# A change to a kernel

A Trainium2 kernel in raw Bass. Each change is traced through the code before it is run; then its result is given, and at the end why.

## The inputs

From the reference program:

~~~python
D_MODEL = 1024
BATCH = 1
SEQ = 256
DEPTH = 2
D_SSM = D_MODEL // 2
SSM_GROUP = 16
SSM_GROUPS = D_SSM // SSM_GROUP
SSM_STATE = 64
DT_MIN = 1e-3
DT_MAX = 1e-1
D_ATTN = D_MODEL - D_SSM
HEAD_DIM = 64
N_HEADS = D_ATTN // HEAD_DIM
MOBA_BLOCK = 256
MOBA_TOPK = 3
Q_CHUNK = 32
REL_BUCKETS = 32
REL_MAX_DIST = 128
CONV_WIDTH = 31
D_CONV = D_MODEL
FFN_HIDDEN = 2816
FFN_CONV_WIDTH = 3
N_EVEN = (DEPTH + 1) // 2
N_ODD = DEPTH // 2
EPS = 1e-6
_first_inputs = first_inputs
_narrow_inputs = first_inputs
GRID_W = 64
CTX_LEN = 256
N_MIXERS = 2
N_MLA = (DEPTH + 1) // 2
N_HYENA = DEPTH // 2
MLA_HEADS = 16
QK_NOPE = 64
QK_ROPE = 32
QK_DIM = QK_NOPE + QK_ROPE
V_HEAD = 64
Q_LORA = 512
KV_LORA = 256
ROPE_THETA = 10000.0
Q_BLOCK = 128
HY_BANDS = 16
HY_POS_DIM = 1 + 2 * HY_BANDS
HY_FILTER_HIDDEN = 64
HY_DECAY_SLOW = math.log(100.0) / 1.5
HY_DECAY_FAST = math.log(100.0) / 0.3
HY_FILTER_INIT = 0.02
D_FF = 2816
F32 = jnp.float32
_drawn_inputs = setup_inputs
def setup_inputs(seed=0):
    out = dict(first_inputs(seed))
    for name, value in second_inputs(seed + 1).items():
        if name != "x":
            out[name + "_2"] = value
    return out
def setup_inputs(seed=0):
    import zlib
    import numpy as np
    out = dict(_drawn_inputs(seed))
    spreads = {}
    factors = {'ctx_2': 8.0,
     'c_ctx_2': 8.0,
     'mod_b_2': 8.0,
     'norm_mix_g_2': 8.0,
     'norm_ffn_g_2': 22.964,
     'mla_w_dq_2': 8.0,
     'mla_g_q_2': 8.0,
     'mla_w_uq_2': 8.0,
     'mla_w_dkv_2': 6.514,
     'mla_g_kv_2': 8.0,
     'mla_w_uk_2': 8.0,
     'mla_w_uv_2': 6.418,
     'mla_w_o_2': 6.906,
     'hy_b_in_2': 8.0,
     'hy_conv_b_2': 8.0,
     'hy_f_b1_2': 4.041,
     'hy_f_freq1_2': 8.0,
     'hy_f_b2_2': 3.249,
     'hy_f_freq2_2': 8.0,
     'hy_decay_2': 4.539,
     'hy_b_out_2': 64.0,
     'ffn_conv_b_2': 61.019}
    for name, (base, spread) in spreads.items():
        noise = np.random.default_rng([zlib.crc32(name.encode()), seed]).standard_normal(out[name].shape)
        drawn = base * np.exp(spread * noise) if base else spread * noise
        out[name] = jnp.asarray(drawn.astype(out[name].dtype))
    for name, factor in factors.items():
        out[name] = (out[name] * factor).astype(out[name].dtype)
    return out
~~~

## The kernel

This version passes the check below. Parts that the changes do not touch are left out, as marked.

~~~python
import math
from contextlib import ExitStack
import numpy as np
import concourse.bass as bass
from concourse import mybir
F32 = mybir.dt.float32
F32R = mybir.dt.float32r
BF16 = mybir.dt.bfloat16
ALU = mybir.AluOpType
ACT = mybir.ActivationFunctionType
AX_X = mybir.AxisListType.X
P = 128
T = 256
D = 1024
DT = D // P
F = 2816
FT = F // P
# ... lines 18 to 27 left out
NOPE, ROPE, VH = 64, 32, 64
# ... lines 29 to 51 left out
def consts():
    t = np.arange(T)
    ident = np.eye(P, dtype=np.float32)
    half = ROPE // 2
# ... lines 56 to 98 left out
def weight_chunks(w):
# ... lines 100 to 105 left out
    for name, n in STREAM:
        if name.startswith("ffn"):
            f = ffn[int(name[3])]
            for part, c in ffn_order():
                yield tiled(f[part][256 * c:256 * c + 256]) if part == "down" else columns_of(f[part], c, 256)
            continue
        for c in range(n):
            if name == "glu":
                yield tiled(w["ssm_glu_w"][0])
            elif name == "cm_in":
                yield columns_of(w["cm_w_in"][0], (c % 2) * 4 + c // 2, 256)
            elif name == "dkv":
                yield tiled((dkv[:, :KVL], rotary)[c])
            elif name == "uq":
                yield tiled((uq[:, 8 * c:8 * c + 8, :NOPE] if c < 2 else uq[:, :, NOPE:]).reshape(QL, 512))
            elif name == "ukv":
                yield tiled(w[("mla_w_uk_2", "mla_w_uv_2")[c]][0])
            elif name == "hy_in":
                yield columns_of(w["hy_w_in_2"][0], HY[c], 256)
            else:
                key = {"ab_in": "ab_w_in", "ab_out": "ab_w_out", "cm_out": "cm_w_out", "dq": "mla_w_dq_2", "mla_out": "mla_w_o_2",
                       "hy_out": "hy_w_out_2"}[name]
                yield columns_of(w[key][0], c, 256)
# ... lines 129 to 155 left out
        self.sem, self.n = sem, 0
# ... lines 157 to 160 left out
def build(nc, A, out):
    with ExitStack() as ctx:
        def sb(name, shape, dt=F32):
            return ctx.enter_context(nc.sbuf_tensor(name, shape, dt))
        names = {}
        def sem(name):
            if name not in names:
                names[name] = ctx.enter_context(nc.semaphore(name))
            return names[name]
        raw = [sb(f"raw{i}", [P, CHUNK]) for i in range(SLOTS)]
# ... lines 171 to 177 stand in the diff
        par = sb("par", [P, PAR_ROWS])
        mod = sb("mod", [P, 5, 48])
        silu_c = sb("silu_c", [P, 24])
        gains = sb("gains", [P, 2, DT])
        std, rstd = sb("std", [P, T]), sb("rstd", [P, T])
        ident = sb("ident_sb", [P, P])
        ones = sb("ones", [P, P])
        zeros = sb("zeros", [P, 512], BF16)
        eps = sb("eps", [P, 1])
        ARENA = 20992
        arena = sb("arena", [P, ARENA])
        def at(off, *shape):
            n = int(np.prod(shape))
            assert off + n <= ARENA, (off, shape)
            v = arena[:, off:off + n]
            if len(shape) == 2:
                v = v.rearrange("p (a b) -> p a b", a=shape[0])
            if len(shape) == 3:
                v = v.rearrange("p (a b c) -> p a b c", a=shape[0], b=shape[1])
            return v
        HALF = DT // 2 * MOD_COLS
        START_SLOTS = 3
        mod_acc = [at(START_SLOTS * HALF + i * 2 * MOD_COLS, 2, MOD_COLS) for i in range(3)]
# ... lines 201 to 206 stand in the diff
        u_t, q_t, k_t = (at(4 * T * i, UT, T) for i in range(3))
        v_tok = at(3 * 4 * T, 2, HEADS * HD)
        PREP = 4 * 4 * T
# ... lines 210 to 221 left out
        padded = at(FREE, DT, T + TAPS - 1)
        sig = at(FREE + DT * (T + TAPS - 1), 2, T)
        mean = at(FREE + DT * (T + TAPS - 1) + 512, T)
# ... lines 225 to 236 left out
        ctx_t = at(FREE + 2048, DT, T)
# ... lines 238 to 253 left out
        hy_cols = sb("hy_cols", [P, 6])
        cols_ = sb("cols", [P, 23, 16])
        small = sb("small", [P, 32])
        g1b = sb("g1b", [P, DT])
        hy_window = hf[:].rearrange("p (a b) c -> p a (b c)", a=2)
        hy_fwd, hy_bwd = at(15360, D), at(16384, D)
        hy_tmp = at(11264 + 2 * T, T)[0:HY_HID, :]
        def mla_s(h, t):
            return hf[:].rearrange("p (a t b) c -> p a t (b c)", a=2, t=2)[:, h % 2, t, :]
        def mla_p(h):
# ... lines 264 to 270 stand in the diff
        Q = {}
        def chunks(name, n):
            Q[name] = sum(k for _, k in stream)
            stream.append((name, n))
        for _name, _count in STREAM:
            chunks(_name, _count)
        LAST_FFN = 3
# ... lines 278 to 280 left out
        hi_done, lo_done, chunk_done = sem("hi_done"), sem("lo_done"), sem("chunk_done")
# ... lines 282 to 285 left out
        for m in range(2 * 4 * MOD_BLOCKS):
# ... lines 287 to 289 left out
            two = late or stage == 3
            buf, landed = ((late_mod_w if late else mla_mod_w, mla_mod_landed) if two else (mod_w, mod_landed))
            key = (two, j % n)
# ... lines 293 to 300 left out
        def ffn_columns(f):
            if f < 2:
                return Q[f"ffn{f}"], [COL["ffn_dw_w"] + (3 * f + t) * FT for t in range(3)], None, COL["ffn_dw_b"] + f * FT, None
            w, b = COL["ffn_conv_w_2"] + (f - 2) * 6 * FT, COL["ffn_conv_b_2"] + (f - 2) * 2 * FT
            return Q[f"ffn{f}"], [w + 2 * t * FT + FT for t in range(3)], [w + 2 * t * FT for t in range(3)], b + FT, b
        def steps_before(f, s):
            return not isinstance(s, int) or f + s > 0
        block = ctx.enter_context(nc.Block())
        def column(name, k=0):
            return lambda t, n=1: par[:, COL[name] + 8 * k + t:COL[name] + 8 * k + t + n]
        def norm_of(src, g, l=None, sh=0, kt=DT, width=D, parts=(h_hi, h_lo)):
            return dict(src=src, kt=kt, width=width, g=g, l=l, sh=sh, parts=parts)
        q_parts = (h_hi[:, 0:QL // P, :], h_lo[:, 0:QL // P, :])
# ... lines 314 to 339 left out
        def _(sp):
            def load(q, i=None):
                s = q % SLOTS
                more = 0 if i is None else 6 * i
                if q >= SLOTS:
                    sp.wait_ge(hi_done, q - SLOTS + 1 + more)
                    sp.wait_ge(lo_done, q - SLOTS + 1 + more)
                src = A["stream"][bass.ds(q + more, 1)].rearrange("o p n -> (o p) n")
                sp.dma_start(raw[s][:], src).then_inc(raw_landed[s], 16)
            def load_mod(m, i=None):
                more = 0 if i is None else 6 * i
                buf, landed, _, n = MOD_HALF[m]
                if m >= n:
                    sp.wait_ge(sem("mod_used"), m - n + 1 + more)
                src = A["mod_stream"][bass.ds(m + more, 1)].rearrange("o p (k n) -> (o p) k n", k=DT // 2)
                sp.dma_start(buf, src).then_inc(landed, 16)
# ... lines 356 to 414 left out
            for name in ("dq", "dkv"):
                load_plain(name)
                if name == "dq":
                    sp.wait_ge(sem("mod_used"), 2 * MB[4])
                    sp.dma_start(ctx_t, A["ctx_t"].rearrange("p (k t) -> p k t", k=DT)).then_inc(sem("ctx_landed"), 16)
                    for n, dst in (("rope_cos", rope_cos), ("rope_sin", rope_sin), ("turn", turn_w)):
                        sp.dma_start(dst, A[n]).then_inc(sem("rope_landed"), 16)
# ... lines 422 to 434 left out
            for n, dst in (("dft", dft), ("idft", idft)):
                sp.dma_start(dst, A[n].rearrange("p (a b t) -> p a b t", a=2, b=2)).then_inc(sem("hy_landed"), 16)
# ... lines 437 to 449 left out
        def _(pool):
# ... lines 451 to 475 left out
            for j in range(ST):
# ... lines 477 to 485 left out
                nc.gpsimd.tensor_tensor(s_[:, 1, :], back_a[:, 1, :], back_b[:, 0, :], ALU.add).then_inc(sem("state_ready"), 1)
# ... lines 487 to 490 left out
        def _(act):
            nxt = [0]
            def hi(q, i=None):
                s = q % SLOTS
                act.wait_ge(raw_landed[s], LANDED[q] + (0 if i is None else 32 * i))
                if q >= SLOTS:
                    act.wait_ge(chunk_done, q - SLOTS + 1 + (0 if i is None else 6 * i))
                nc.scalar.activation(w_hi[s][:], raw[s][:], ACT.Copy).then_inc(hi_done, 1)
# ... lines 499 to 502 left out
            def square(n, p):
                nc.scalar.activation(tiles_of(sq, p), tiles_of(NORMS[n]["src"], p), ACT.Square).then_inc(sem("sq_ready"), 1)
# ... lines 505 to 556 left out
            for c in range(8):
                q = Q["ab_in"] + c
                act.wait_ge(chunk_done, q + 1)
                src = bank[4 + (FILL["ab_in"] + c) % 2][:].rearrange("p (a b) -> p a b", a=2)
                if c < 6:
                    dst = (u_t, q_t, k_t)[c // 2][:, (c % 2) * 2:(c % 2) * 2 + 2, :]
                else:
                    dst = v_tok[:, :, (c - 6) * 256:(c - 5) * 256]
# ... lines 565 to 567 left out
                nc.scalar.activation(dst, src, ACT.Copy).then_inc(bank_free, 1)
                hi_upto(q + 3)
            pT = [hf[:, 4 + 2 * i:6 + 2 * i, :] for i in range(2)]
            for h in range(HEADS):
# ... lines 572 to 578 left out
                nc.scalar.activation(pT[h % 2], bank[6][:].rearrange("p (a b) -> p a b", a=2), ACT.Copy).then_inc(sem("probs_t"), 1)
                act.wait_ge(sem("head_done"), h + 1)
                r = 64 * (h % 2)
                nc.scalar.activation(q_t[r:r + 64, h // 2, :], bank[7][r:r + 64, 0:T], ACT.Copy).then_inc(sem("att_out"), 1)
            act.wait_ge(sem("att_out"), HEADS)
            for p in range(2):
                nc.scalar.activation(tiles_of(h_hi, 2 + p), tiles_of(q_t, p), ACT.Copy).then_inc(sem("part_hi"), 1)
            for n in range(UT):
                act.wait_ge(sem("y_ready"), n + 1)
                nc.scalar.activation(y_ssm[:, n, :], y_ssm[:, n, :], ACT.Gelu_apprx_tanh).then_inc(sem("gelu_done"), 1)
                if n % 2:
                    act.wait_ge(sem("gelu_done"), n + 1)
                    nc.scalar.activation(tiles_of(a_hi, n // 2), tiles_of(y_ssm, n // 2), ACT.Copy).then_inc(sem("part_hi"), 1)
            q = Q["glu"]
            act.wait_ge(chunk_done, q + 1)
            for n in range(UT):
                c0 = COL["ssm_glu_b"] + n
                ins = nc.scalar.activation(u_t[:, n, :], half(4 + n // 2, n % 2), ACT.Sigmoid, bias=par[:, c0:c0 + 1])
                if n % 2:
                    ins.then_inc(bank_free, 1)
            for p in range(2):
                act.wait_ge(sem("ssm_out"), p + 1)
                nc.scalar.activation(tiles_of(h_hi, p), tiles_of(u_t, p), ACT.Copy).then_inc(sem("part_hi"), 1)
            hi_upto(q + 3)
            projection_norm("ab_out", 1)
            def filter_hidden(n):
                act.wait_ge(sem("hy_angle"), n + 1)
                nc.scalar.activation(hid[n], angle[0], ACT.Sin).then_inc(sem("hy_hid"), 1)
            def ffn(f):
                last, two = f == LAST_FFN, f >= 2
                q0, wb, wu, bb, bu_ = ffn_columns(f)
                center = 1 if two else 2
                done = f * (FT // 2)
                def step(s, q, i=None):
# ... lines 613 to 630 stand in the diff
                    act.wait_ge(sem("conv_done"), steps + 1)
                    nc.scalar.activation(gate_s, gate_c, ACT.Silu).then_inc(sem("silu_ready"), 1)
                    yield
                    act.wait_ge(sem("act_ready"), steps + 1)
                    nc.scalar.activation(slot_hi(q), act_f, ACT.Copy)\
                        .then_inc(sem("act_hi"), 1)
                    yield
                def slot_hi(q):
                    k = 2 * (((q - q0 + 1) // 3) % 2)
                    return a_hi[:, k:k + 2, :]
                def run(s, q, nq, i=None):
# ... lines 642 to 647 stand in the diff
                next(g)
                hi(q0 + 3)
# ... lines 650 to 657 stand in the diff
                    turns = 5
                with act.Fori(0, turns) as i:
                    run(2 * i + 1, q0 + 2, q0 + 5, i)
# ... lines 661 to 667 left out
            for p in range(4):
                q, fill = Q["cm_in"] + 2 * p, FILL["cm_in"] + 2 * p
                hi_upto(q + 3)
                act.wait_ge(chunk_done, q + 2)
                if p:
                    act.wait_ge(bank_free, fill)
                for e in range(2):
                    c0 = COL["cm_b_in"] + DT + 2 * p + e
                    ins = nc.scalar.activation(sig[:, e, :], half(4 + (fill + 1) % 2, e), ACT.Sigmoid, bias=par[:, c0:c0 + 1])
                ins.then_inc(sem("sig_ready"), 1)
                hi_upto(q + 4)
                for e in range(2):
                    for t in range(PE_TAPS):
# ... lines 681 to 683 left out
                        nc.scalar.activation(diag[n], ident[:], ACT.Copy, scale=par[:, c0:c0 + 1]).then_inc(sem("diag_ready"), 1)
# ... lines 685 to 701 left out
            def evacuate(name, n, dst):
                fill = FILL[name] + n
                nc.scalar.activation(dst, bank[4 + fill % 2][:].rearrange("p (a b) -> p a b", a=2), ACT.Copy).then_inc(bank_free, 1)
# ... lines 705 to 709 left out
            for c in range(2):
                act.wait_ge(chunk_done, Q["dq"] + c + 1)
# ... lines 712 to 716 left out
            act.wait_ge(chunk_done, Q["dkv"] + 1)
# ... lines 718 to 721 left out
            act.wait_ge(chunk_done, Q["dkv"] + 2)
# ... lines 723 to 738 left out
            for c in range(3):
                act.wait_ge(chunk_done, Q["uq"] + c + 1)
# ... lines 741 to 751 left out
            def kv_ready(n):
                if n % 8 == 7:
                    act.wait_ge(chunk_done, Q["ukv"] + n // 8 + 1)
# ... lines 755 to 780 left out
            def mla_result(h):
                act.wait_ge(sem("mla_head"), h + 1)
                r = 64 * (h % 2)
                nc.scalar.activation(q_head[r:r + 64, h - h % 2, :], bank[7][r:r + 64, 0:T], ACT.Copy).then_inc(sem("mla_out"), 1)
                if h % 4 == 3:
                    act.wait_ge(sem("mla_out"), h + 1)
                    nc.scalar.activation(tiles_of(h_hi, h // 4), attended(h // 4), ACT.Copy).then_inc(sem("part_hi"), 1)
            mla_exp(0)
            for h in range(MH):
                for t in range(2):
                    k = 8 * (h % 2) + 4 * t
                    act.wait_ge(sem("mla_recip"), 2 * h + t + 1)
                    ins = nc.scalar.activation(mla_s(h, t), mla_s(h, t), ACT.Copy, scale=small[:, k + 3:k + 4])
# ... lines 794 to 799 left out
                for e in range(2):
                    ins = nc.scalar.activation(mla_p(h)[:, 2 * e:2 * e + 2, :], bank[4 + e][:].rearrange("p (a b) -> p a b", a=2), ACT.Copy)
                ins.then_inc(sem("mla_probs_t"), 1)
                if h:
                    mla_result(h - 1)
            mla_result(MH - 1)
            projection_norm("mla_out", 11)
# ... lines 807 to 812 stand in the diff
                if j >= 2:
                    act.wait_ge(sem("hy_conv"), j - 1)
                for e in range(2):
                    c0 = COL["hy_b_in_2"] + 2 * c + e
                    ins = nc.scalar.activation(z_b[j % 2][:, e, :], half(4 + fill % 2, e), ACT.Identity, bias=par[:, c0:c0 + 1])
# ... lines 818 to 826 left out
                if j in HY_FILTER:
                    n = HY_FILTER.index(j)
                    act.wait_ge(sem("filter_done"), n + 1)
                    for part, dst in enumerate((f_re, f_im)):
                        for ft in range(2):
                            ins = nc.scalar.activation(dst[:, ft, 512 * n:512 * n + 512], bank[2 * part + ft][:], ACT.Copy)
                    ins.then_inc(sem("filter_ready"), 1)
                if j in HY_TURN:
                    n = HY_TURN.index(j)
                    act.wait_ge(sem("v_turned"), n + 1)
                    nc.scalar.activation(hy_v[:, :, 256 * n:256 * n + 256], bank[6 + n % 2][:].rearrange("p (a b) -> p a b", a=2), ACT.Copy)\
                        .then_inc(sem("hy_v_ready"), 1)
            for p in range(4):
                act.wait_ge(sem("hy_y_ready"), p + 1)
                nc.scalar.activation(tiles_of(h_hi, p), z_c[:, DT + 2 * p:DT + 2 * p + 2, :], ACT.Copy).then_inc(sem("part_hi"), 1)
# ... lines 842 to 845 left out
        def _(dve):
            chain = Count(sem("dve_chain"))
# ... lines 848 to 850 left out
            def lo(q, i=None):
                s = q % SLOTS
                dve.wait_ge(hi_done, q + 1 + (0 if i is None else 6 * i))
# ... lines 854 to 861 left out
            def mod_block(b, c0, i=None, merge=False):
                per = 0 if i is None else i
# ... lines 864 to 888 left out
                if merge:
                    chain_wait(last[1])
                    nc.vector.tensor_tensor(acc[:, 0, :], acc[:, 0, :], acc[:, 1, :], ALU.add).then_inc(sem("mod_used"), 1)
            more = [0]
            def chain_wait(n):
                dve.wait_ge(chain.sem, n + more[0])
# ... lines 895 to 902 left out
            def reduce_angle(dst, src, tmp):
                two_pi = 2 * np.pi
                hi_ = 6.28125
# ... lines 906 to 975 left out
                        ins = nc.vector.scalar_tensor_tensor(hf[:, k, :], v["src"][:, k, :], gain(k), rstd[:], ALU.mult, ALU.mult)
# ... lines 977 to 1021 left out
            def y_out(n):
                c0 = COL["ssm_d"] + n
                dve.wait_ge(sem("ssm_y_done"), 4 * n + 4)
                nc.vector.scalar_tensor_tensor(y_ssm[:, n, :], u_t[:, n, :], par[:, c0:c0 + 1], bank[4 + n % 2][:, 0:T],
                                               ALU.mult, ALU.add).then_inc(sem("y_ready"), 1)
            def head(h):
# ... lines 1028 to 1034 left out
                nc.vector.scalar_tensor_tensor(s, bank[3][:].rearrange("p (a b) -> p a b", a=2), HD ** -0.5,
                                               sq[:, 2 * (h % 4):2 * (h % 4) + 2, :], ALU.mult, ALU.add).then_inc(sem("scores_used"), 1)
# ... lines 1037 to 1049 left out
            def part_lower(n, dst, src, up):
                dve.wait_ge(sem("part_hi"), n)
                nc.vector.tensor_tensor(dst, src, up.bitcast(F32), ALU.subtract).then_inc(sem("part_ready"), 1)
            for p, n in enumerate(PART["attention"]):
                part_lower(n, tiles_of(h_lo, 2 + p), tiles_of(q_t, p), tiles_of(h_hi, 2 + p))
# ... lines 1055 to 1059 left out
            for p, n in enumerate(PART["ssm"]):
                part_lower(n, tiles_of(h_lo, p), tiles_of(u_t, p), tiles_of(h_hi, p))
            lo_upto(Q["glu"] + 3)
            def add_to_x(name, l, g):
                for c in range(4):
                    dve.wait_ge(chunk_done, Q[name] + c + 1)
                    for e in range(2):
                        k = 2 * c + e
                        ins = nc.vector.scalar_tensor_tensor(x[:, k, :], half(4 + (FILL[name] + c) % 2, e), mod[:, l, g + k:g + k + 1],
                                                             x[:, k, :], ALU.mult, ALU.add)
# ... lines 1070 to 1075 left out
            def filter_angle(n):
                dve.wait_ge(sem("hy_mlp"), n + 1)
                if n:
                    dve.wait_ge(sem("hy_hid"), 1)
                link(nc.vector.tensor_scalar(angle[1], bank[6][0:HY_HID, 0:T], hy_cols[0:HY_HID, 2 * n:2 * n + 1],
                                             hy_cols[0:HY_HID, 2 * n + 1:2 * n + 2], ALU.add, ALU.mult))
                reduce_angle(angle[0], angle[1], hy_tmp).then_inc(sem("hy_angle"), 1)
            def ffn(f, l, b0, c0):
                last, two = f == LAST_FFN, f >= 2
                q0, wb, wu, _, _ = ffn_columns(f)
                done = f * (FT // 2)
                def taps(dst, b, w, s):
                    n = [None, None]
                    shifts = ((0, 1), (2, -1)) if two else ((1, 1), (0, 2))
                    for k, (tap, d) in enumerate(shifts):
# ... lines 1091 to 1097 stand in the diff
                    return ins
# ... lines 1099 to 1115 stand in the diff
                    yield
                    dve.wait_ge(sem("act_hi"), steps + 1)
                    k = 2 * (((q - q0 + 1) // 3) % 2)
                    nc.vector.tensor_tensor(a_lo[:, k:k + 2, :], act_f, a_hi[:, k:k + 2, :].bitcast(F32), ALU.subtract)\
                        .then_inc(sem("act_lo"), 1)
                    yield
                def run(s, q, nq, i, blocks):
# ... lines 1123 to 1128 stand in the diff
                            mod_block(b0 + blocks[k], c0, i, merge=True)
                g = step(0, q0)
                next(g)
                lo(q0 + 3)
# ... lines 1133 to 1140 stand in the diff
                with dve.Fori(0, turns) as i:
                    more[0] = per_turn * i
                    run(2 * i + 1, q0 + 2, q0 + 5, i, {0: 0, 2: 1})
# ... lines 1144 to 1146 left out
                more[0] = 0
# ... lines 1148 to 1151 left out
                if b0 is not None:
                    mod_block(b0 + 15, c0, merge=True)
                for k in range(DT):
                    if k < DT - 2:
                        dve.wait_ge(sem("down_done"), 3 * f + k // 2 + 1)
                    else:
                        dve.wait_ge(chunk_done, q0 + 33)
                    ins = nc.vector.scalar_tensor_tensor(x[:, k, :], half(k // 2, k % 2), mod[:, l, 40 + k:41 + k], x[:, k, :],
                                                         ALU.mult, ALU.add)
                    if k % 2:
                        ins.then_inc(sem("x_ready"), 1)
                if b0 is not None:
# ... lines 1164 to 1169 left out
            def bias_to_x(name, l):
                link(nc.vector.tensor_tensor(g1b[:], mod[:, l, 16:24], columns(name), ALU.mult))
                for k in range(DT):
                    ins = nc.vector.tensor_scalar(x[:, k, :], x[:, k, :], g1b[:, k:k + 1], None, ALU.add)
# ... lines 1174 to 1183 left out
            def add_taps(p):
                dve.wait_ge(sem("diag_used"), 2 * PE_TAPS * (p + 1))
                h_ = hf[:, 2 * p:2 * p + 2, :]
                nc.vector.tensor_tensor(h_, h_, bank[p % 3][:].rearrange("p (a b) -> p a b", a=2), ALU.add).then_inc(sem("conv_out"), 1)
            for p in range(4):
# ... lines 1189 to 1191 left out
                for e in range(2):
                    k = 2 * p + e
                    c0 = COL["cm_b_in"] + k
                    ins = nc.vector.scalar_tensor_tensor(padded[:, k, TAPS - 1:], half(4 + fill % 2, e), par[:, c0:c0 + 1], sig[:, e, :],
                                                         ALU.add, ALU.mult)
# ... lines 1197 to 1231 left out
            for p in range(4):
                dve.wait_ge(sem("ln_silu"), p + 1)
                link(nc.vector.tensor_copy(tiles_of(h_hi, p), tiles_of(hf, p)))
                nc.vector.tensor_tensor(tiles_of(h_lo, p), tiles_of(hf, p), tiles_of(h_hi, p).bitcast(F32), ALU.subtract).then_inc(sem("h_ready"), 1)
            dve.wait_ge(sem("ctx_mod_done"), CTX_BLOCKS)
            link(nc.vector.tensor_tensor(mod[:, 2, 0:16], bank[3][:, 0:16], par[:, COL["mod_b_2"]:COL["mod_b_2"] + 16], ALU.add))
# ... lines 1238 to 1255 left out
            nc.vector.tensor_tensor(k_pe[:, 1, :], k_pe[:, 1, :], q_p[:, 0, :], ALU.add).then_inc(sem("k_pe_ready"), 1)
# ... lines 1257 to 1268 left out
            nc.vector.tensor_tensor(q_p, q_p, q_raw, ALU.add).then_inc(sem("q_pe_ready"), 1)
# ... lines 1270 to 1277 left out
            def mla_lower(p):
                part_lower(PART["mla_out"][p], tiles_of(h_lo, p), attended(p), tiles_of(h_hi, p))
# ... lines 1280 to 1291 left out
            mod_out(4, MB[4] + MOD_BLOCKS, "mod_b_2", 48)
            add_to_x("mla_out", 3, 16)
            norm(11)
            lo_upto(Q["mla_out"] + 6)
# ... lines 1296 to 1301 stand in the diff
                dve.wait_ge(sem("filter_ready"), 2)
                part = slice(512 * n, 512 * n + 512)
                for ft in range(2):
                    fr, fi = f_re[:, ft, part], f_im[:, ft, part]
# ... lines 1306 to 1314 left out
                    ins = nc.vector.tensor_tensor(y_im[:, ft, part], p2, p3, ALU.add)
# ... lines 1316 to 1319 left out
            for j, c in enumerate(HY):
# ... lines 1321 to 1327 left out
                for tap, d in ((1, 0), (0, 1), (2, -1)):
                    for e in range(2):
                        k = 2 * c + e
                        w = par[:, cw + 24 * tap + k:cw + 24 * tap + k + 1]
                        if tap == 1:
                            ins = nc.vector.tensor_scalar(z_c[:, k, :], zb[:, e, :], w, par[:, cb + k:cb + k + 1], ALU.mult, ALU.add)
                        else:
                            chain_wait(n[e])
                            o, i_ = (z_c[:, k, 1:], zb[:, e, 0:T - 1]) if d > 0 else (z_c[:, k, 0:T - 1], zb[:, e, 1:])
                            ins = nc.vector.scalar_tensor_tensor(o, i_, w, o, ALU.mult, ALU.add)
# ... lines 1338 to 1344 left out
                if j in HY_TAPS:
# ... lines 1346 to 1355 left out
                    nc.vector.tensor_tensor(hy_s[:, t, :], hy_fwd, hy_bwd, ALU.add)
                    nc.vector.tensor_tensor(hy_d[:, t, :], hy_fwd, hy_bwd, ALU.subtract).then_inc(sem("filter_taps"), 1)
            bias_to_x("hy_b_out_2", 4)
            def hy_lower(p):
                part_lower(PART["hy_out"][p], tiles_of(h_lo, p), z_c[:, DT + 2 * p:DT + 2 * p + 2, :], tiles_of(h_hi, p))
# ... lines 1361 to 1382 left out
        def _(pe):
# ... lines 1384 to 1395 left out
            def mod_turn(b, column, i=None, parts=2):
                ring = sums_of(b)
                pe.wait_ge(sem("mod_used"), 2 * b + 2 + (0 if i is None else 6 * i))
# ... lines 1399 to 1423 left out
            def chunk_ready(q, i=None):
                pe.wait_ge(lo_done, q + 1 + (0 if i is None else 6 * i))
            def w_at(q, k, kt, c0, n=P):
                s, w = q % SLOTS, CHUNK // kt
                return w_hi[s][:, k * w + c0:k * w + c0 + n], w_lo[s][:, k * w + c0:k * w + c0 + n]
            def feature_chunk(q, fill, kt, hh, hl, staged=None, order=None):
# ... lines 1430 to 1432 left out
                for n in range(tiles):
# ... lines 1434 to 1436 left out
                    for j, k in enumerate(order):
                        if staged is not None and n == 0 and j % 2 == 0:
                            pe.wait_ge(staged[0], staged[1][j // 2])
                        ins = three(half(bb, n % 2), w_at(q, k, kt, n * P), (hh[:, k, :], hl[:, k, :]), j == 0, j == kt - 1)
                ins.then_inc(chunk_done, 1)
# ... lines 1442 to 1452 left out
            for c in range(6, 8):
# ... lines 1454 to 1461 left out
                ins.then_inc(chunk_done, 1)
                late_turn(c - 1)
            late_turn(7)
            def bu(j):
# ... lines 1466 to 1468 left out
                for e in range(2):
                    ins = nc.tensor.matmul(half(j % 3, e), b_turned[r, e, j // 4, :], u_t[r, j // 4, :], start=True, stop=True)
# ... lines 1471 to 1480 left out
            def scores(h):
# ... lines 1482 to 1484 left out
                for t in range(2):
                    ins = nc.tensor.matmul(half(3, t), q_t[r, h // 2, t * P:(t + 1) * P], k_t[r, h // 2, :], start=True, stop=True)
# ... lines 1487 to 1519 left out
            def filter_layer(n):
                if n:
                    pe.wait_ge(sem("hy_hid"), 1)
                else:
                    pe.wait_ge(sem("hy_net_landed"), 16 * 7)
                nc.tensor.matmul(bank[6][0:HY_HID, 0:T], hy_w[n], (pos, hid[0])[n], start=True, stop=True).then_inc(sem("hy_mlp"), 1)
            def ffn(f, b0):
                q0 = Q[f"ffn{f}"]
# ... lines 1528 to 1534 stand in the diff
                        if j == 0:
                            pe.wait_ge(sem("conv_done"), done + s) if steps_before(f, s) else None
                        else:
                            pe.wait_ge(sem("act_ready"), done + s) if steps_before(f, s) else None
                        for n in range(2):
                            for k in range(DT):
                                if staged is not None and j + n == 0 and k % 2 == 0:
                                    pe.wait_ge(staged[0], staged[1][k // 2])
                                ins = three(half(4 + j, n), w_at(q + j, k, DT, n * P), (h_hi[:, k, :], h_lo[:, k, :]), k == 0, k == DT - 1)
                        ins.then_inc(chunk_done, 1)
                def down(s, q, i=None, last=False):
                    chunk_ready(q, i)
# ... lines 1547 to 1551 left out
                    for k, n in order:
                        ins = three(half(n // 2, n % 2), w_at(q, k, 2, n * P), (a_hi[:, k0 + k, :], a_lo[:, k0 + k, :]),
                                    False, last and k == 1, skip_group_check=True)
                        if last and k == 1 and n % 2 and n < DT - 1:
# ... lines 1556 to 1563 stand in the diff
                        up_gate(s, q, i)
                        if b0 is not None and e:
                            mod_turn(b0 + 1, 9 * i + 3, i, parts=1)
                        down(s - 1, q + 2, i)
                        if b0 is not None:
                            mod_turn(b0 + 2 * e, 9 * i + 6 * e, i, parts=1)
                down(10, q0 + 32, last=True)
                if b0 is not None:
# ... lines 1572 to 1581 left out
            def conv_taps(p):
# ... lines 1583 to 1585 left out
                for e in range(2):
                    for t in range(PE_TAPS):
                        n, t0 = e * PE_TAPS + t, TAPS - PE_TAPS + t
                        pe.wait_ge(sem("diag_ready"), 2 * PE_TAPS * p + n + 1)
                        nc.tensor.matmul(half(p % 3, e), diag[n], padded[:, 2 * p + e, t0:t0 + T], start=(t == 0),
# ... lines 1591 to 1599 left out
            for p in range(4):
                for c in range(2 * p, 2 * p + 2):
                    feature_chunk(Q["cm_in"] + c, FILL["cm_in"] + c, DT, h_hi, h_lo, staged=None if c else h_of(2))
# ... lines 1603 to 1619 left out
            for c in range(2):
                feature_chunk(Q["dq"] + c, FILL["dq"] + c, DT, h_hi, h_lo, staged=None if c else h_of(6))
# ... lines 1622 to 1624 left out
            for c in range(2):
# ... lines 1626 to 1633 left out
                ins.then_inc(chunk_done, 1)
# ... lines 1635 to 1640 left out
            for c in range(3):
                feature_chunk(Q["uq"] + c, FILL["uq"] + 2 * c, QL // P, h_hi, h_lo, staged=None if c else h_of(8))
# ... lines 1643 to 1645 left out
            for b in range(2):
                for e in range(2):
                    ins = nc.tensor.matmul(half(b, e), turn_w, q_raw[:, 2 * b + e, :], start=True, stop=True)
                ins.then_inc(sem("q_turned"), 1)
            pe.wait_ge(sem("h_ready"), H[11])
            for c in range(2):
                q = Q["ukv"] + c
                chunk_ready(q)
                for n in range(8):
                    fill = FILL["ukv"] + 8 * c + n
                    pe.wait_ge(bank_free, fill - 1)
                    for k in range(KVL // P):
                        hh, hl = (kv_part(v)[:, k].rearrange("p a b -> p (a b)") for v in (a_hi, a_lo))
                        if c == 0:
                            ins = three(bank[4 + fill % 2][:], w_at(q, k, KVL // P, n * P), (hh, hl), k == 0, k == 1)
                        else:
                            tok = slice((n // 2) * P, (n // 2 + 1) * P)
                            ins = three(bank[4 + fill % 2][:], w_at(q, k, KVL // P, (n % 2) * 512, 512), (hh[:, tok], hl[:, tok]),
                                        k == 0, k == 1, swap=True)
                    ins.then_inc(chunk_done if n == 7 else sem("kv_filled"), 1)
# ... lines 1666 to 1698 left out
                if h:
                    mla_values(h - 1)
            mla_values(MH - 1)
# ... lines 1702 to 1707 stand in the diff
                if j in HY_TAPS:
                    t = HY_TAPS.index(j)
                    pe.wait_ge(sem("hy_hid"), 2)
# ... lines 1711 to 1741 left out
            for c in range(4):
# ... lines 1743 to 1745 left out
                for e in range(2):
                    k = 2 * c + e
                    for part, y in enumerate((y_re, y_im)):
                        for ft in range(2):
                            ins = nc.tensor.matmul(half(4 + fill % 2, e), y[:, ft, k * P:(k + 1) * P], idft[:, part, ft, :],
# ... lines 1751 to 1755 left out
def kernel(**inputs):
# ... lines 1757 to 1761 left out
    for name, a in list(laid_out(w).items()) + list(consts().items()):
        a = np.ascontiguousarray(a)
        arrays["in_" + name] = a
        A[name] = nc.dram_tensor("in_" + name, a.shape, mybir.dt.from_np(a.dtype), kind="ExternalInput").ap()
# ... lines 1766 to 1769 left out
~~~

## The check

Each version is built for the chip and then run in the instruction-level simulator with its race detector on. The run must end, and the outputs must be finite and agree with the reference within bounds. A version can fail by a data race, a semaphore race, a deadlock, NaN or inf, wrong values, a read of memory that it has not written, or a refusal by the build. The simulator fills memory that was never written with NaN and refuses most reads of bytes that still belong to an earlier tile.

## Change 1, to the kernel above

~~~diff
--- before.py
+++ after.py
@@ -171,7 +171,8 @@
         w_hi = [sb(f"w_hi{i}", [P, CHUNK], F32R) for i in range(SLOTS)]
         w_lo = [sb(f"w_lo{i}", [P, CHUNK], F32R) for i in range(SLOTS)]
         x = sb("x", [P, DT, T])
-        h_hi, h_lo = sb("h_hi", [P, DT, T], F32R), sb("h_lo", [P, DT, T], F32R)
+        h_both = sb("h_both", [P, 2, DT, T], F32R)
+        h_hi, h_lo = h_both[:, 0], h_both[:, 1]
         a_hi, a_lo = sb("a_hi", [P, DT, T], F32R), sb("a_lo", [P, DT, T], F32R)
         hf = sb("hf", [P, DT, T])
         sq = sb("sq", [P, DT, T])
@@ -201,6 +202,7 @@
         ffn0 = START_SLOTS * HALF + 3 * 2 * MOD_COLS
         gate_c, up_c, gate_s, act_f = (at(ffn0 + 512 * i, 2, T) for i in range(4))
         FREE = ffn0 + 4 * 512
+        gate_z, up_z = (at(FREE + 512 * i, 2, T) for i in range(2))
         mod_w = [at((0 if i < START_SLOTS else FREE - START_SLOTS * HALF) + i * HALF, DT // 2, MOD_COLS) for i in range(MOD_SLOTS)]
         e_re, e_im = at(FREE, ST, T), at(FREE + ST * T, ST, T)
         TAIL = FREE + 2 * ST * T
@@ -264,7 +266,8 @@
             return sq[:, 4 * (h % 2):4 * (h % 2) + 4, :]
         def kv_part(v):
             return v[:, 0:4, :].rearrange("p (a b) c -> p a b c", a=2)
-        bank = [ctx.enter_context(nc.psum_tensor(f"bank{i}", [P, 512], F32)) for i in range(8)]
+        banks = ctx.enter_context(nc.psum_tensor("banks", [P, 8, 512], F32))
+        bank = [banks[:, i] for i in range(8)]
         def half(b, e):
             return bank[b][:, e * T:(e + 1) * T]
         stream = []
@@ -613,18 +616,26 @@
                     more = 0 if i is None else 6 * i
                     steps = done + s
                     act.wait_ge(chunk_done, q + 1 + more)
+                    if two:
+                        sums = (f - 2) * (FT // 2) + s + 1
+                        nc.scalar.activation(gate_z, banks[:, 4:6, 0:T], ACT.Copy).then_inc(sem("gate_copied"), 1)
+                        yield
+                        act.wait_ge(sem("gate_sum"), sums)
                     for e in range(2):
-                        ins = nc.scalar.activation(gate_c[:, e, :], half(4, e), ACT.Identity,
+                        ins = nc.scalar.activation(gate_c[:, e, :], gate_z[:, e, :] if two else half(4, e), ACT.Identity,
                                                    scale=par[:, bass.ds(wb[center] + 2 * s + e, 1)],
                                                    bias=par[:, bass.ds(bb + 2 * s + e, 1)])
                     ins.then_inc(sem("tap_ready"), 1)
+                    if two:
+                        act.wait_ge(chunk_done, q + 2 + more)
+                        nc.scalar.activation(up_z, banks[:, 6:8, 0:T], ACT.Copy).then_inc(sem("up_copied"), 1)
                     yield
                     if two:
-                        act.wait_ge(chunk_done, q + 2 + more)
+                        act.wait_ge(sem("up_sum"), sums)
                         if steps_before(f, s):
                             act.wait_ge(sem("act_ready"), steps)
                         for e in range(2):
-                            ins = nc.scalar.activation(up_c[:, e, :], half(5, e), ACT.Identity,
+                            ins = nc.scalar.activation(up_c[:, e, :], up_z[:, e, :], ACT.Identity,
                                                        scale=par[:, bass.ds(wu[center] + 2 * s + e, 1)],
                                                        bias=par[:, bass.ds(bu_ + 2 * s + e, 1)])
                         ins.then_inc(sem("up_tap_ready"), 1)
@@ -642,6 +653,8 @@
                     g = step(s, q, i)
                     for k in range(3):
                         next(g)
+                        if two and k == 2:
+                            next(g)
                         if nq + k < NQ or i is not None:
                             hi(nq + k, i)
                 g = step(0, q0)
@@ -650,8 +663,8 @@
                 next(g)
                 hi(q0 + 4)
                 next(g)
-                if f == 2:
-                    filter_hidden(1)
+                if two:
+                    next(g)
                 if last:
                     turns = 4
                 else:
@@ -807,6 +820,7 @@
             filter_hidden(0)
             ffn(2)
             norm_x(12, 12)
+            filter_hidden(1)
             for j, c in enumerate(HY):
                 q, fill = Q["hy_in"] + j, FILL["hy_in"] + j
                 act.wait_ge(chunk_done, q + 1)
@@ -1091,7 +1105,8 @@
                         for e in range(2):
                             if k:
                                 chain_wait(n[e])
-                            o, src = (dst[:, e, d:], half(b, e)[:, 0:T - d]) if d > 0 else (dst[:, e, 0:T - 1], half(b, e)[:, 1:T])
+                            v = b[:, e, :] if two else half(b, e)
+                            o, src = (dst[:, e, d:], v[:, 0:T - d]) if d > 0 else (dst[:, e, 0:T - 1], v[:, 1:T])
                             ins = nc.vector.scalar_tensor_tensor(o, src, par[:, bass.ds(w[tap] + 2 * s + e, 1)], o, ALU.mult, ALU.add)
                             if not k:
                                 n[e] = chain.on(ins)
@@ -1099,17 +1114,26 @@
                 def step(s, q, i=None):
                     more_q = 0 if i is None else 6 * i
                     steps = done + s
+                    if two:
+                        sums = (f - 2) * (FT // 2) + s + 1
+                        dve.wait_ge(sem("gate_copied"), sums)
+                        nc.vector.tensor_tensor(gate_z, gate_z, banks[:, 4:6, T:2 * T], ALU.add).then_inc(sem("gate_sum"), 1)
+                        yield
                     dve.wait_ge(sem("tap_ready"), steps + 1)
-                    taps(gate_c, 4, wb, s).then_inc(sem("conv_done"), 1)
+                    taps(gate_c, gate_z if two else 4, wb, s).then_inc(sem("conv_done"), 1)
+                    if two:
+                        dve.wait_ge(sem("up_copied"), sums)
+                        nc.vector.tensor_tensor(up_z, up_z, banks[:, 6:8, T:2 * T], ALU.add).then_inc(sem("up_sum"), 1)
                     yield
                     value = bank[5][:].rearrange("p (a b) -> p a b", a=2)
                     if two:
                         dve.wait_ge(sem("up_tap_ready"), (f - 2) * (FT // 2) + s + 1)
-                        taps(up_c, 5, wu, s).then_inc(sem("up_done"), 1)
+                        taps(up_c, up_z, wu, s).then_inc(sem("up_done"), 1)
                         value = up_c
                         dve.wait_ge(sem("up_done"), (f - 2) * (FT // 2) + s + 1)
                     dve.wait_ge(sem("silu_ready"), steps + 1)
-                    dve.wait_ge(chunk_done, q + 2 + more_q)
+                    if not two:
+                        dve.wait_ge(chunk_done, q + 2 + more_q)
                     if steps_before(f, s):
                         dve.wait_ge(sem("act_hi"), steps)
                     nc.vector.tensor_tensor(act_f, value, gate_s, ALU.mult).then_inc(sem("act_ready"), 1)
@@ -1123,6 +1147,8 @@
                     g = step(s, q, i)
                     for k in range(3):
                         next(g)
+                        if two and k == 2:
+                            next(g)
                         if nq + k < NQ or i is not None:
                             lo(nq + k, i)
                         if b0 is not None and k in blocks:
@@ -1133,8 +1159,8 @@
                 next(g)
                 lo(q0 + 4)
                 next(g)
-                if f == 2:
-                    filter_angle(1)
+                if two:
+                    next(g)
                 turns = 4 if last else 5
                 start = chain.n
                 per_turn = (8 if two else 4) + (3 * 7 if b0 is not None else 0)
@@ -1296,6 +1322,7 @@
             filter_angle(0)
             ffn(2, 3, None, None)
             norm(12)
+            filter_angle(1)
             cw, cb = COL["hy_conv_w_2"], COL["hy_conv_b_2"]
             def product(n):
                 dve.wait_ge(sem("spectrum"), n + 1)
@@ -1528,7 +1555,27 @@
                 done = f * (FT // 2)
                 for b in range(4):
                     nc.tensor.matmul(bank[b][:], zeros[:, 0:P], zeros[:], start=True, stop=False, skip_group_check=True)
+                def wide(s, q, i=None, staged=None):
+                    for j in range(2):
+                        chunk_ready(q + j, i)
+                        if steps_before(f - 2, s):
+                            pe.wait_ge(sem(("gate_sum", "up_sum")[j]), (f - 2) * (FT // 2) + s)
+                        elif j:
+                            pe.wait_ge(sem("hy_angle"), 1)
+                        for n in range(2):
+                            b = bank[4 + 2 * j + n]
+                            for k in range(DT):
+                                if staged is not None and j + n == 0 and k % 2 == 0:
+                                    pe.wait_ge(staged[0], staged[1][k // 2])
+                                hi_, lo_ = w_at(q + j, k, DT, n * P)
+                                nc.tensor.matmul(b.rearrange("p (a b) -> p a b", a=2), hi_, h_both[:, :, k, :], start=k == 0, stop=False,
+                                                 skip_group_check=True)
+                                ins = nc.tensor.matmul(b[:, T:2 * T], lo_, h_hi[:, k, :], start=False, stop=k == DT - 1,
+                                                       skip_group_check=True)
+                        ins.then_inc(chunk_done, 1)
                 def up_gate(s, q, i=None, staged=None):
+                    if f >= 2:
+                        return wide(s, q, i, staged)
                     more = 0 if i is None else 6 * i
                     for j in range(2):
                         chunk_ready(q + j, i)
@@ -1556,8 +1603,6 @@
                             ins.then_inc(sem("down_done"), 1)
                     ins.then_inc(chunk_done, 1)
                 up_gate(0, q0, staged=h_of(FFN_NORM[f]))
-                if f == 2:
-                    filter_layer(1)
                 with pe.Fori(0, 5) as i:
                     for e in range(2):
                         s, q = 2 * i + 1 + e, q0 + 2 + 3 * e
@@ -1702,6 +1747,7 @@
             projection("mla_out", 11, part_of("mla_out"))
             filter_layer(0)
             ffn(2, None)
+            filter_layer(1)
             norm_sum(12)
             for j in range(len(HY)):
                 feature_chunk(Q["hy_in"] + j, FILL["hy_in"] + j, DT, h_hi, h_lo, staged=None if j else h_of(12))
~~~

### Trace

1. Hunks in order.
- h_hi and h_lo become views of `h_both` [P,2,8,256].
- `gate_z`, `up_z` are added at arena FREE and FREE+512.
- Eight bank tensors become slices of `banks` [P,8,512].
- ACT `step` for f>=2: copy, wait for sum, tap, up copy, one more yield. New semaphores gate_copied, gate_sum, up_copied, up_sum.
- ACT `run` and prologue take a fourth `next`. `filter_hidden(1)` moves after `norm_x(12, 12)`.
- DVE `taps` reads `v`. DVE `step` adds both sums and drops a chunk_done wait for f>=2. The `next` calls match ACT, and `filter_angle(1)` moves after `norm(12)`.
- PE gains `wide` over banks 4 to 7. `filter_layer(1)` moves between `ffn(2, None)` and `norm_sum(12)`.

2. Views. `h_both[:, 0]` is [P,8,256], so `h_hi[:, k, :]`, `h_hi[:, 0:QL // P, :]` and `.bitcast(F32)` on slices keep their meaning. SBUF bytes are unchanged. `banks` takes 8 × 2 KiB = 16 KiB per partition, the whole PSUM as before, and `bank[i]` is one 2 KiB bank. `bank[6][0:HY_HID, 0:T]` still resolves.

3. Matmul arithmetic. For tile n the output is `bank[4 + 2 * j + n]`: gate 4,5 and up 6,7. The wide matmul streams `h_both[:, :, k, :]`, 2×256 = 512 columns, into one bank of 512 fp32, which is the limit the Trainium skill's PSUM page gives. Columns 0:256 hold w_hi·h_hi and 256:512 hold w_hi·h_lo. The second matmul adds w_lo·h_hi to columns 256:512.
At k=0 `start` clears the bank's bits and writes all 512 columns, so each later matmul accumulates. Each bank has one open group at a time. The final `stop` names only the right half. Does the left half suffer? That page says `last_mm` has no effect, and both calls carry `skip_group_check=True`. The left-plus-right sum gives the three products that `three` gave.

4. Operand legality. ACT reads `banks[:, 4:6, 0:T]`, [P,2,256], into `gate_z` of the same shape. DVE adds `gate_z` and `banks[:, 4:6, T:2 * T]`: one PSUM input, one SBUF input, fp32 out. `banks[:, 6:8, ...]` is alike. A later dim stepping one bank stays in the same partition, which is intended.

5. Yields. ACT for f>=2: yield 1 after gate_copied, 2 after tap_ready and up_copied, 3 after silu, 4 after act_hi. DVE: 1 after gate_sum, 2 after conv_done and up_sum, 3 after act_ready, 4 after act_lo. `run` calls three plus one at k==2, and the prologue three plus one. f<2 still has three. The counts agree.

6. Deadlock by hand, f=2, s=0 (q0). PE: gate to 4,5, chunk_done q0+1; then j=1. `steps_before(0, 0)` is false, so it waits hy_angle 1, given by DVE `filter_angle(0)`, which needs hy_mlp from `filter_layer(0)`, earlier on PE. No cycle.
ACT copies the gate; DVE waits gate_copied 1, gives gate_sum 1; ACT taps, waits chunk_done q0+2, copies up; DVE does the taps, waits up_copied 1, gives up_sum 1; ACT waits it. Each wait points to earlier work on the other queue.
Middle, s=1, q=q0+2, nq=q0+5: PE waits gate_sum 1 and up_sum 1, then runs down(0), which needs step 0 only. SLOTS is left out; the prologue prefetch distance is unchanged, and `hi(nq)` comes after gate s, `hi(nq + 1)` after ACT waited for up s, `hi(nq + 2)` after step s is finished, as before or later. The down chunk that can gate the last does not depend on step s.
Last, s=10: sums=11. For f=3, s=0, PE waits gate_sum 11, already reached, and ACT waits 12. The counts carry over.

7. Bank reuse. Gate s+1 into 4,5 waits gate_sum for step s, which follows the ACT copy through gate_copied. Up likewise. At f=2, s=0 the gate waits staged h first, which follows `add_to_x` reading banks 4,5. Bank 6 is closed by `pe.wait_ge(sem("hy_angle"), 1)`. Bank 7's last printed reader is `mla_result`, ahead of the projection that feeds the staged h. The new PSUM accesses are not left to queue order.

8. SBUF hazards on gate_z and up_z. The next gate copy on ACT follows its own wait conv_done for step s, so the DVE taps have finished reading. The next up copy follows act_ready for step s, and DVE gives that after waiting up_done. DVE reads gate_z in `taps` after tap_ready, which follows gate_sum: the same-engine read after write, which the DRAIN does not make safe, is fenced through ACT. up_z goes through up_tap_ready.

9. The removed wait `dve.wait_ge(chunk_done, q + 2 + more_q)`. It also protected the ring in a_lo: step s writes the slot that down(s-2) read. Now act_lo waits act_hi, which follows ACT's chunk_done q+2 wait; PE matmuls complete in order, and up s is issued after down(s-2). So the slot is free. w_lo is fenced through hi_done, which follows ACT's chunk_done wait.

10. Does per_turn still hold? `taps` puts two increments on chain for gate and two for up: 4 per step, 8 per turn. The new sums increment their own semaphores. `filter_angle(1)` now links after the loop and no longer before `start = chain.n`; either way the count is taken where it stands.

11. Moved filter layer. PE `filter_layer(1)` writes bank 6 after `down(10, ...)`. That needs step 10's activations, hence up_sum 22−11=11, so both bank 6 readers have finished (the wait inside `down` is left out). Order afterwards: PE filter_layer(1), norm_sum(12); DVE norm(12), filter_angle(1); ACT norm_x, filter_hidden(1). ACT gives squares before it waits for hy_angle 2, so nothing closes a cycle. The later hy_hid 2 wait is satisfied. Does norm_sum share bank 6? Its body is left out. But `filter_layer(0)` already follows the mla_out projection, and no printed line puts a norm there.

12. Arena. gate_z and up_z occupy FREE to FREE+1024. `padded`, the late mod slots and e_re overlay it, all used before ffn(2). ctx_t starts at FREE+2048, clear of them. hid[0] must now live through ffn(2); its address, and the SP waits before the dft and idft loads, are left out. No printed line shows an overlap.

13. Weighing. No fault was found in printed lines. The riskiest new access is PE writing banks 6 and 7 in `wide`, closed by the hy_angle wait on the first trip and up_sum thereafter. The remaining risk is unseen hyena buffers near FREE or a load gated on hy_hid. The forecast is a pass.

Verdict before the run: it passes the check (chance of passing: 75 in 100).

### Result

The version passed the check. It also gave the right result on a Trainium2 chip.

## Why change 1 passed

A near version failed with a data race:

~~~text
PsumBankConflict: PSUM bank conflict (core 0): PE WRITE(banks) and the earlier DVE READ(banks) both use PSUM bank 6, partitions 0-31, and nothing orders them: the earlier instruction is DVE instruction #1514 and engine PE is only synchronized with DVE instructions through #1512.
[cut]
~~~

From that version to this one:

~~~diff
--- before.py
+++ after.py
@@ -1559,5 +1559,5 @@
                     for j in range(2):
                         chunk_ready(q + j, i)
-                        if steps_before(f, s):
+                        if steps_before(f - 2, s):
                             pe.wait_ge(sem(("gate_sum", "up_sum")[j]), (f - 2) * (FT // 2) + s)
                         elif j:
~~~

The riskiest place is the first trip of `ffn(2, None)`. `wide` puts its up sums in banks 6 and 7; the old `up_gate` used `half(4 + j, n)`, banks 4 and 5. `filter_angle(0)` has DVE read `bank[6][0:HY_HID, 0:T]` just before.

With f=2, s=0, `steps_before(f - 2, s)` tests 0 > 0, which is false. At j=1 PE takes `elif j:` and waits for `hy_angle` 1. `reduce_angle(...)` gives that after the linked read of bank 6.

The near version called `steps_before(f, s)`: 2 > 0 is true. PE then waited for `up_sum` at least (2 - 2) × 11 + 0 = 0, which is met at once, and the `elif` was skipped. The message reports PE writing and DVE reading bank 6 with nothing ordering them. It names instructions #1514 and #1512, not source lines; likely the read is the `tensor_scalar` of `filter_angle(0)`.

The deciding rule is in the message and in the Trainium skill's PSUM page: two engines on one bank and quadrant must be ordered. The page makes the collision a hardware error on trn2; the near version on a chip is not run. In the kernel before the change, `up_gate` left bank 6 alone, and `filter_layer(1)` waited for `hy_hid` 1 before writing it.

The trace in hindsight. The forecast was right. Step 7 decided it, with step 6 showing that the `hy_angle` wait closes no cycle.

Step 13 is false where it says "up_sum thereafter". At f=3, s=0 the wait asks for (3 - 2) × 11 + 0 = 11, a count already reached in `ffn(2, None)`, so it orders none of the hyena accesses to banks 6 and 7. The printed ones rest on `pe.wait_ge(sem("hy_hid"), 2)` and on ACT's `hy_v` copies, which precede its `part_hi` work for `hy_out` and so the staged h.

Step 6 is false where it says "as before or later": on ACT `hi(nq)` now comes ahead of the gate tap and `hi(nq + 1)` ahead of the Silu, both earlier than before, though still after the same `chunk_done` waits for q + 1 and q + 2.

Steps 3 (the body of `three`), 6 (SLOTS), 11 (norm_sum) and 12 (hid[0], the load waits) rested on left-out lines. The pass settles them for the simulator, and the chip run gave the right result.

To carry over. When a change moves matmul sums into a PSUM bank that another phase uses, evaluate the first-trip guard with real numbers: a wait for a count of 0 orders nothing, and a count reached in an earlier phase says nothing about later readers of that bank.
